# A change to a kernel

A Trainium2 kernel in raw Bass for eight cores. Each change is traced through the code before it is run; then its result is given, and at the end why.

## The inputs

From the reference program:

~~~python
D_MODEL = 1024
BATCH = 8
SEQ = 8192
DEPTH = 1
EPS = 1e-6
D_FF = 2816
A_WIDTH = 1024
A_GROUPS = 8
A_GROUP_DIM = A_WIDTH // A_GROUPS
A_CHUNK = 128
B_HEADS = 4
B_KEY_DIM = D_MODEL // 2
B_VAL_DIM = D_MODEL
B_HEAD_K = B_KEY_DIM // B_HEADS
B_HEAD_V = B_VAL_DIM // B_HEADS
B_GATE_RANK = 16
B_GATE_TAU = 16.0
B_CHUNK = 64
IN_SIZES = (A_WIDTH, A_WIDTH,
            B_KEY_DIM, B_KEY_DIM,
            B_VAL_DIM, B_VAL_DIM,
            B_GATE_RANK,
            2 * D_MODEL)
D_IN = sum(IN_SIZES)
kernel_name = "hybrid_gmlp_gla_macaron_block"
def setup_inputs(seed: int = 0) -> dict:
    key = jax.random.key(seed)
    ks = iter(jax.random.split(key, 32))
    L = DEPTH
    def w(shape, fan_in):
        return jax.random.normal(next(ks), shape, jnp.float32) * fan_in ** -0.5
    def gain(shape):
        return 1.0 + 0.1 * jax.random.normal(next(ks), shape, jnp.float32)
    def small(shape, scale):
        return scale * jax.random.normal(next(ks), shape, jnp.float32)
    return {
        "x": jax.random.normal(next(ks), (BATCH, SEQ, D_MODEL), jnp.float32),
        "ffn1_norm": gain((L, D_MODEL)),
        "ffn1_w_in": w((L, D_MODEL, 2 * D_FF), D_MODEL),
        "ffn1_w_out": w((L, D_FF, D_MODEL), D_FF),
        "mix_norm": gain((L, D_MODEL)),
        "w_in": w((L, D_MODEL, D_IN), D_MODEL),
        "b_gate": small((L, 2 * D_MODEL), 0.1),
        "a_ln_gain": gain((L, A_WIDTH)),
        "a_ln_bias": small((L, A_WIDTH), 0.02),
        "a_w_s": w((L, A_GROUPS, A_CHUNK, A_CHUNK), A_CHUNK),
        "a_b_s": gain((L, A_GROUPS, A_CHUNK)),
        "b_w_alpha": w((L, B_GATE_RANK, B_KEY_DIM), B_GATE_RANK),
        "b_b_alpha": small((L, B_KEY_DIM), 0.5),
        "b_head_norm": gain((L, B_HEADS, B_HEAD_V)),
        "w_proj_a": w((L, A_WIDTH, D_MODEL), A_WIDTH),
        "w_proj_b": w((L, B_VAL_DIM, D_MODEL), B_VAL_DIM),
        "w_o": w((L, D_MODEL, D_MODEL), D_MODEL),
        "ffn2_norm": gain((L, D_MODEL)),
        "ffn2_w_in": w((L, D_MODEL, 2 * D_FF), D_MODEL),
        "ffn2_w_out": w((L, D_FF, D_MODEL), D_FF),
        "final_norm": gain((D_MODEL,)),
    }
~~~

## The kernel

This version passes the check below. Parts that the changes do not touch are left out, as marked.

~~~python
import numpy as np
from contextlib import ExitStack
import concourse.bass as bass
import concourse.mybir as mybir
from concourse.bass_utils import run_bass_kernel_spmd
F32 = mybir.dt.float32
BF16 = mybir.dt.bfloat16
AF = mybir.ActivationFunctionType
ALU = mybir.AluOpType
AX = mybir.AxisListType
D = 1024
DFF = 2816
# ... lines 13 to 24 left out
SHARED = {
    "v_setup": ("zero", "negh", "smask_1", "wm", "ws_part", "nba", "tabA", "t_zero", "ident", "hgh"),
    "v_norm": ("sums_read", "rs_part", "rs_moved", "rs_sum", "rs_spread", "rstd"),
    "v_first": ("in_scaled", "in_gated", "row_a_scaled", "row_a_out"),
# ... lines 29 to 75 left out
def write_program(nc, es, S, n_pass):
# ... lines 77 to 130 left out
    CN = {"F1": 0, "MX": 8, "F2": 16, "FIN": 24}
# ... lines 132 to 204 left out
    def tensor_program(e):
        held = [None] * 8
        turn = [0]
        def bank(mm, key, freed):
            b = turn[0] % 8
            turn[0] += 1
# ... lines 211 to 260 left out
        def row_a(m, blk):
            u = ("F1A", "f1o", m)
            W = weights(u)
            b = bank("row_a", (blk, m), ("row_a_out", blk, m))
# ... lines 265 to 278 left out
        def decay_alr(blk, hi):
            b = bank("alr_mm", (blk,), ("alr4", blk))
            e.wait_ge(*S.at("norm_h", "MX", blk, 7))
# ... lines 282 to 346 left out
        def mixer(p, hi):
            uk, uq = (p, "mw", MW["k"]), (p, "mw", MW["q"])
            W = weights(uk)
            for h in range(4):
                b = bank("k_mm", (p, h), ("k_dec", p, h))
                for kc in range(8):
                    if h == 0:
                        e.wait_ge(*S.at("norm_h", "MX", p, kc))
# ... lines 355 to 362 left out
            tok_pair(p, hi, 0, ("vb0", "vb1"), "vb_mm", "vb")
# ... lines 364 to 367 left out
            tok_pair(p, hi, 1, ("vb0", "vb1"), "vb_mm", "vb")
# ... lines 369 to 372 left out
            tok_pair(p, hi, 2, ("vb0", "vb1"), "vb_mm", "vb")
            kv(p, 1)
            scores(p, 3)
            tok_pair(p, hi, 3, ("vb0", "vb1"), "vb_mm", "vb")
            kv(p, 2)
            tok_pair(p, hi, 0, ("va0", "va1"), "va_mm", "va")
            kv(p, 3)
            for s in range(1, 4):
                tok_pair(p, hi, s, ("va0", "va1"), "va_mm", "va")
# ... lines 382 to 424 left out
        def decay(blk, hi, i):
            if i == 0:
                decay_alr(blk, hi)
            elif blk == 1:
                decay_heads(blk, (i - 1,))
            elif i == 1:
# ... lines 431 to 471 left out
        for _ in range(8):
# ... lines 473 to 498 left out
        for p in range(n_pass):
# ... lines 500 to 503 left out
            elif p == 1:
# ... lines 505 to 508 left out
            elif p < LAST:
# ... lines 510 to 536 left out
    def scalar_program(e):
        table = [None]
        turn = [0]
# ... lines 540 to 543 left out
        taken = [None] * 4
        def temp(what, key, freed):
            i = turn[0] % 4
            turn[0] += 1
            if taken[i]:
                e.wait_ge(*S.at(*taken[i]))
            taken[i] = freed
# ... lines 551 to 566 left out
        def silu_a(blk, c):
            tables("silu")
            i = S.get("tp", blk, c)
            e.wait_ge(*S.at("in_scaled", blk, c))
            e.activation(out=ta[:, i, :], in_=ta[:, i, :], func=AF.Silu).then_inc(*S.up("in_silu", blk, c))
        def decay_head(blk, h):
            t = temp("dec", (blk, h), ("scan", blk, h))
# ... lines 574 to 579 left out
        def decay_exp(blk, h):
            tables("exp")
            e.wait_ge(*S.at("scan", blk, h))
# ... lines 583 to 585 left out
        def vb(p, s, half):
            e.wait_ge(*S.at("vb_mm", p, s, half))
            e.copy(out=vbm[:, 2 * s + half, :], in_=ps[S.get("bank", "vb_mm", p, s, half)][:]).then_inc(
# ... lines 589 to 598 left out
        def va(p, s, half):
            tables("gelu")
            e.wait_ge(*S.at("va_mm", p, s, half))
            e.activation(out=Gv(s, half), in_=ps[S.get("bank", "va_mm", p, s, half)][:], func=AF.Gelu).then_inc(
# ... lines 603 to 607 left out
        def head_scale(p):
# ... lines 609 to 612 left out
            elif p:
# ... lines 614 to 616 left out
            e.wait_ge(*S.at("ss_ln", p))
            e.activation(out=rs[:], in_=rs[:], func=AF.Exp, scale=-0.5).then_inc(*S.up("ss_rs", p))
            e.wait_ge(*S.at("ss_rs", p))
            if p < 2:
                return
            e.dma_start(out=rs_d, in_=rs[0:128:32, :]).then_inc(*S.dma("rs_out", p))
        def head_copy(p, h):
            for q in range(2):
                ins = e.copy(out=rh(h)[32 * q:32 * q + 32, :], in_=rs[32 * h:32 * h + 32, :])
            ins.then_inc(*S.up("rh_s", p, h))
        def head_spread(p):
            e.wait_ge(*S.at("rs_out", p))
            e.dma_start(out=EEf[:, 2048:4096], in_=rs_d.rearrange("h n -> (h n)").partition_broadcast(128)).then_inc(
                *S.dma("rh", p))
        def r_tanh(p, t):
            tile = temp("r", (p, t), ("og", p, t))
            tables("gelu", "silu")
            e.wait_ge(*S.at("r_mm", p, t))
            e.activation(out=tile, in_=ps[S.get("bank", "r_mm", p, t)][:], func=AF.Tanh, scale=0.5).then_inc(
                *S.up("r_tanh", p, t))
        def u_gelu(p, m):
            t = temp("u", (p, m), ("u", p, m))
            tables("gelu")
            e.wait_ge(*S.at("u_mm", p, m))
            e.activation(out=t, in_=ps[S.get("bank", "u_mm", p, m)][:], func=AF.Gelu).then_inc(*S.up("u_gelu", p, m))
        def g_tanh(p, m, br):
            t = temp("g", (p, m, br), ("merged", p, m))
            tables("gelu", "silu")
            e.wait_ge(*S.at("g_mm", p, m, br))
            e.activation(out=t, in_=ps[S.get("bank", "g_mm", p, m, br)][:], func=AF.Tanh,
                         bias=bgh[:, 8 * br + m:8 * br + m + 1], scale=0.5).then_inc(*S.up("g_tanh", p, m, br))
        def silu(f, blk, c):
            t = temp("f", (f, blk, c), ("gated", f, blk, c))
            tables("silu")
            e.wait_ge(*S.at("fa_mm", f, blk, c))
            e.activation(out=t, in_=ps[S.get("bank", "fa_mm", f, blk, c)][:], func=AF.Silu).then_inc(
                *S.up("silu", f, blk, c))
        def norm_squares(kind, blk):
            for c in range(8):
                if kind == "F1":
                    ready = (f"x{buf(blk)}{c // 2}", blk)
                elif kind == "MX":
                    ready = ("row_a_out", blk, c) if blk < 3 else ("x_ffn", "F1", blk, c)
                elif kind == "F2":
                    ready = ("x_mix", blk, c)
                else:
                    ready = ("x_ffn", "F2", blk, c)
                square(kind, blk, c, ready)
                yield
        for c in range(8):
            e.wait_ge(*S.at(f"xp0{c}"))
            if c > 3:
                e.wait_ge(*S.at("sum0", c - 4))
            e.activation(out=ta[:, c % 4, :].bitcast(BF16)[:, 0:512], in_=X[0][:, c, :], func=AF.Square).then_inc(
                *S.up("sq0", c))
        tables("exp")
        e.wait_ge(*S.at("sum0", 7))
        e.activation(out=rstd[:], in_=ps[S.get("bank", "sum0")][:], func=AF.Ln, bias=eps_c, scale=1.0 / D).then_inc(
            *S.up("ln0"))
        e.wait_ge(*S.at("ln0"))
        e.activation(out=rstd[:], in_=rstd[:], func=AF.Exp, scale=-0.5).then_inc(*S.up("rstd0"))
        for c in range(3):
            square("F1A", 1, c, (f"xp1{c}",))
        silu_a(0, 0)
        silu_a(0, 1)
        for c in range(3, 8):
            square("F1A", 1, c, (f"xp1{c}",))
        silu_a(1, 0)
        silu_a(1, 1)
        for c in range(3):
            square("F1A", 2, c, (f"x2{c // 2}", 2))
        silu_a(0, 2)
        silu_a(0, 3)
        for c in range(3, 8):
            square("F1A", 2, c, (f"x2{c // 2}", 2))
        for blk, j in [(1, 1), (0, 2), (2, 0), (2, 1), (1, 2), (2, 2)] + \
                [(blk, j) for j in range(3, 11) for blk in range(3)]:
            silu_a(blk, 2 * j)
# ... lines 695 to 701 stand in the diff
            decay_exp(0, h)
# ... lines 703 to 710 stand in the diff
                e.wait_ge(*S.at("t_zero"))
            e.wait_ge(*S.at("q_dec", p, 0))
            e.copy(out=Sbf(0), in_=Tst[:].rearrange("p h n -> p (h n)")).then_inc(*S.up("sbf", p, 0, 3))
            vb(p, 0, 0)
# ... lines 715 to 730 stand in the diff
                va(p, s, 1)
            for t in range(8):
                o_square(p, t)
                r_tanh(p, t)
            head_scale(p)
            if p >= 2:
                fill = norm_squares("F1", p + 1) if not last else norm_squares("F2", p - 1)
            for m in range(8):
                if early and m < 4:
                    head_copy(p, m)
                u_gelu(p, m)
                if not early and m == 0:
                    head_spread(p)
            for m in range(8):
                g_tanh(p, m, 0)
                g_tanh(p, m, 1)
                next(fill, None)
                next(fill, None)
                if p == 0 and m >= 5:
                    decay_head(1, m - 5)
                    decay_exp(1, m - 5)
            if p == 0:
                decay_head(1, 3)
                decay_exp(1, 3)
                continue
            if p == 1:
                silu("F2", 0, 0)
                for c in range(1, NF):
                    silu("F2", 0, c)
                    if c == 1:
                        fill = norm_squares("MX", 2)
                    next(fill, None)
                    next(fill, None)
                nxt = 2
            elif not last:
                fill = norm_squares("F2", p - 1)
                for c in range(NF):
                    silu("F1", p + 1, c)
                    if c > 0:
                        next(fill, None)
                        next(fill, None)
                for _ in norm_squares("MX", p + 1):
                    pass
                for c in range(NF):
                    silu("F2", p - 1, c)
                nxt = p + 1
            else:
                fill = norm_squares("F2", p)
                silu("F2", p - 1, 0)
                for c in range(1, NF):
                    silu("F2", p - 1, c)
                    next(fill, None)
                    next(fill, None)
                for _ in norm_squares("FIN", p - 1):
                    pass
                for c in range(NF):
                    silu("F2", p, c)
                break
            fill = norm_squares("FIN", p - 1)
            next(fill)
            for h in range(4):
                decay_head(nxt, h)
                decay_exp(nxt, h)
                next(fill)
            for _ in fill:
                pass
        x = X[buf(LAST)]
        for m in range(4):
            square("END", LAST, m, ("x_ffn", "F2", LAST, m))
        for half in range(2):
            tk = slice(half * 256, half * 256 + 256)
            for m in range(4, 8):
                t = temp("end", (half, m), ("end_add", half, m))
                e.wait_ge(*S.at("x_end", half, m))
                e.activation(out=t[:, 0:256], in_=x[:, m, tk], func=AF.Square).then_inc(*S.up("end_square", half, m))
            tables("exp")
            e.wait_ge(*S.at("end_sum", half))
            e.activation(out=rstd[:, tk], in_=ps[S.get("bank", "end_sum", half)][:, 0:256], func=AF.Ln, bias=eps_c,
                         scale=1.0 / D).then_inc(*S.up("end_ln", half))
            e.wait_ge(*S.at("end_ln", half))
            e.activation(out=rstd[:, tk], in_=rstd[:, tk], func=AF.Exp, scale=-0.5).then_inc(*S.up("end_rstd", half))
    def vector_program(e):
        fill = [iter(())]
        norms = [0]
        tp = [0]
        def step(n=1):
            for _ in range(n):
                next(fill[0], None)
        def flush():
            for _ in fill[0]:
                pass
        def sq_add(kind, blk, c):
            e.wait_ge(*S.at("square", kind, blk, c))
            if c > 1:
                e.wait_ge(*S.at("sq_add", kind, blk, c - 1))
            e.tensor_tensor(out=acc[:], in0=acc[:], in1=tq[:, c % 2, :], op=ALU.add).then_inc(
                *S.up("sq_add", kind, blk, c))
        def sums_to_pool(kind, blk, t):
            n = norms[0]
            norms[0] += 1
            R = rq[:, 0:64]
            e.wait_ge(*S.at("sq_add", kind, blk, 7))
            e.transpose(out=t, in_=acc[:]).then_inc(*S.up("sums_read", n))
            e.wait_ge(*S.at("sums_read", n))
            e.tensor_reduce(out=R[:, 0:16], in_=t.rearrange("p (t n) -> p t n", t=16), axis=AX.X,
                            op=ALU.add).then_inc(*S.up("rs_part", n))
            e.wait_ge(*S.at("rs_part", n))
            for q in range(1, 4):
                ins = e.tensor_copy(out=R[0:32, 16 * q:16 * q + 16], in_=R[32 * q:32 * q + 32, 0:16])
            ins.then_inc(*S.up("rs_moved", n))
            e.wait_ge(*S.at("rs_moved", n))
            e.tensor_reduce(out=rq[0:32, 64:80], in_=R[0:32, :].rearrange("p (q t) -> p t q", q=4), axis=AX.X,
                            op=ALU.add).then_inc(*S.up("rs_sum", kind, blk))
        def scale_from_pool(kind, blk, t):
            e.wait_ge(*S.at("rs_pow", kind, blk))
            for q in range(1, 4):
                ins = e.tensor_copy(out=rq[32 * q:32 * q + 32, 64:80], in_=rq[0:32, 64:80])
            ins.then_inc(*S.up("rs_spread", kind, blk))
            e.wait_ge(*S.at("rs_spread", kind, blk))
            e.transpose(out=t.rearrange("p (t n) -> p t n", t=16),
                        in_=rq[:, 64:80].unsqueeze(2).to_broadcast([128, 16, 32])).then_inc(*S.up("rstd", kind, blk))
        def norm(kind, blk, hi=None):
            x = X[buf(blk)]
            for c in range(1, 8):
                sq_add(kind, blk, c)
                yield
            sums_to_pool(kind, blk, rstd[:])
            yield
            yield
            yield
            scale_from_pool(kind, blk, rstd[:])
            yield
            e.wait_ge(*S.at("rstd", kind, blk))
            for c in range(8):
                dst = x[:, c, :] if hi is None else H[hi][:, c, :]
                e.scalar_tensor_tensor(out=dst, in0=x[:, c, :], scalar=cols[:, CN[kind] + c:CN[kind] + c + 1],
                                       in1=rstd[:], op0=ALU.mult, op1=ALU.mult).then_inc(*S.up("norm_h", kind, blk, c))
                if hi is not None or c % 2:
                    yield
        def raw_h(blk, c, arrived):
            e.wait_ge(*S.at(*arrived))
            e.tensor_scalar(out=Hx[blk][:, c, :], in0=X[blk][:, c, :], scalar1=cols[:, c:c + 1], scalar2=None,
                            op0=ALU.mult).then_inc(*S.up("raw_h", blk, c))
        def cast_piece(j, c):
            e.wait_ge(*S.at(f"wf{c}", j))
            e.tensor_copy(out=ring[:, j, 512 * c:512 * c + 512], in_=EEf[:, 512 * c:512 * c + 512]).then_inc(
                *S.up("w_cast", j, c))
        def in_scale(blk, c):
            i = tp[0] % 4
            tp[0] += 1
            S.put(("tp", blk, c), i)
            e.wait_ge(*S.at("in_a", blk, c))
            e.tensor_tensor(out=ta[:, i, :], in0=ps[S.get("bank", "in_a", blk, c)][:], in1=rs0[blk],
                            op=ALU.mult).then_inc(*S.up("in_scaled", blk, c))
        def in_gate(blk, c):
            e.wait_ge(*S.at("in_silu", blk, c))
            e.wait_ge(*S.at("in_b", blk, c))
# ... lines 888 to 894 stand in the diff
                            op=ALU.mult).then_inc(*S.up("row_a_scaled", blk, m))
            e.wait_ge(*S.at("row_a_scaled", blk, m))
            e.scalar_tensor_tensor(out=X[blk][:, m, :], in0=ta[:, i, :], scalar=0.5, in1=X[blk][:, m, :],
                                   op0=ALU.mult, op1=ALU.add).then_inc(*S.up("row_a_out", blk, m))
        def alr_copy(blk):
            e.wait_ge(*S.at("alr_mm", blk))
            e.tensor_copy(out=alr4, in_=ps[S.get("bank", "alr_mm", blk)][:]).then_inc(*S.up("alr4", blk))
            e.wait_ge(*S.at("alr4", blk))
            e.tensor_tensor(out=alr4[0:32, :], in0=alr4[0:32, :], in1=alr4[32:64, :], op=ALU.add)
            e.tensor_tensor(out=alr4[64:96, :], in0=alr4[64:96, :], in1=alr4[96:128, :], op=ALU.add).then_inc(
                *S.up("alr2", blk))
            e.wait_ge(*S.at("alr2", blk))
            e.tensor_tensor(out=alr[0:32, :], in0=alr4[0:32, :], in1=alr4[64:96, :], op=ALU.add).then_inc(
                *S.up("alr1", blk))
            e.wait_ge(*S.at("alr1", blk))
            for h in range(1, 4):
                ins = e.tensor_copy(out=alr[32 * h:32 * h + 32, :], in_=alr[0:32, :])
            ins.then_inc(*S.up("alr", blk))
        def scan(blk, h):
            e.wait_ge(*S.at("dec_ln", blk, h))
            e.tensor_tensor_scan(out=E2(h), data0=smask[:], data1=ta[:, S.get("ta", "dec", blk, h), :], initial=0.0,
                                 op0=ALU.mult, op1=ALU.add).then_inc(*S.up("scan", blk, h))
        def chunk_decay(blk, h):
            e.wait_ge(*S.at("e1", blk, h))
            e.tensor_copy(out=dcol[:, 4 * h:4 * h + 4],
                          in_=E1(h).rearrange("p (s n) -> p s n", s=4)[:, :, 127]).then_inc(*S.up("dcol", blk, h))
        def x_row(done, mm, mmkey, dst):
            e.wait_ge(*S.at(mm, *mmkey))
            e.scalar_tensor_tensor(out=dst, in0=ps[S.get("bank", mm, *mmkey)][:], scalar=0.5, in1=dst,
                                   op0=ALU.mult, op1=ALU.add).then_inc(*S.up(*done))
        def gated(f, blk, c):
            e.wait_ge(*S.at("silu", f, blk, c))
            e.wait_ge(*S.at("fb_mm", f, blk, c))
            e.tensor_tensor(out=Bt[:, c, :], in0=ps[S.get("bank", "fb_mm", f, blk, c)][:],
                            in1=ta[:, S.get("ta", "f", f, blk, c), :], op=ALU.mult).then_inc(
                                *S.up("gated", f, blk, c))
        def score_mask(p, s):
            e.wait_ge(*S.at("sc_mm", p, s))
            e.tensor_tensor(out=scm(s).rearrange("p (h n) -> p h n", h=4),
                            in0=ps[S.get("bank", "sc_mm", p, s)][:].rearrange("p (h n) -> p h n", h=4),
                            in1=mask1[:].unsqueeze(1).to_broadcast([128, 4, 128]), op=ALU.mult).then_inc(
                                *S.up("scm", p, s))
        def state(p, s):
            for h in range(4):
                if h % 2 == 0:
                    e.wait_ge(*S.at("kv_mm", p, s, h // 2))
                e.wait_ge(*S.at("sbf", p, s, h if s else 3))
                sc = 1.0 if s == 0 else dcol[:, 4 * h + s - 1:4 * h + s]
                o = (h % 2) * 256
                e.scalar_tensor_tensor(out=Tst[:, h, :], in0=Tst[:, h, :], scalar=sc,
                                       in1=ps[S.get("bank", "kv_mm", p, s, h // 2)][:, o:o + 256],
                                       op0=ALU.mult, op1=ALU.add).then_inc(*S.up("t_new", p, s, h))
        def ln_stats(p, s):
            for half in range(2):
                e.wait_ge(*S.at("va", p, s, half))
                ins = e.bn_stats(out=bn6(s)[:, 6 * half:6 * half + 6], in_=Gv(s, half))
            ins.then_inc(*S.up("bn", p, s))
            e.wait_ge(*S.at("bn", p, s))
            e.bn_aggr(out=mv(s), in_=bn6(s)).then_inc(*S.up("mv", p, s))
        def ln_apply(p, s):
            e.wait_ge(*S.at("ln_pow", p, s))
            e.tensor_scalar(out=uT[:, :, tok(s)], in0=G2(s).rearrange("p (g n) -> p g n", g=8),
                            scalar1=mv(s)[:, 0:1], scalar2=mv(s)[:, 1:2], op0=ALU.subtract,
                            op1=ALU.mult).then_inc(*S.up("ln", p, s))
        def r_gated(p, t):
            tile = ta[:, S.get("ta", "r", p, t), :]
            e.wait_ge(*S.at("r_tanh", p, t))
            e.scalar_tensor_tensor(out=tile, in0=tile, scalar=1.0, in1=ps[S.get("bank", "r_mm", p, t)][:], op0=ALU.add,
                                   op1=ALU.mult).then_inc(*S.up("r_gated", p, t))
            e.wait_ge(*S.at("r_gated", p, t))
            e.wait_ge(*S.at("o_sq", p, t))
            e.wait_ge(*S.at("ln", p, t // 2))
            e.tensor_tensor(out=Gt(t), in0=ps[S.get("bank", "o_mm", p, t)][:], in1=tile, op=ALU.mult).then_inc(
                *S.up("og", p, t))
        def head_copies(p):
            e.wait_ge(*S.at("ss_rs", p))
            for h in range(4):
                for q in range(2, 4):
# ... lines 973 to 1007 left out
        def mix_rows(p):
            for m in range(8):
                x_row(("x_mix", p, m), "wo_mm", (p, m), X[buf(p)][:, m, :])
                step()
# ... lines 1012 to 1048 left out
        scale_from_pool("F1A", 2, rs0[2])
        e.wait_ge(*S.at("rstd", "F1A", 2))
        for blk, j in [(0, 2), (2, 0), (2, 1), (1, 2), (2, 2)] + [(blk, j) for j in range(3, 11) for blk in range(3)]:
            for c in (2 * j, 2 * j + 1):
                in_scale(blk, c)
                in_gate(blk, c)
        def constants():
            e.memset(smask[:], 1.0).then_inc(*S.up("smask_1"))
            e.wait_ge(*S.at("smask_1"))
            e.memset(smask[:].rearrange("p (s n) -> p s n", s=4)[:, :, 0:1], 0.0)
            e.wait_ge(*S.at("c_walr"))
            e.tensor_copy(out=walr[:].rearrange("p k n -> p (k n)"), in_=walr_st)
            e.wait_ge(*S.at("c_wal"))
            e.tensor_copy(out=wal4[:], in_=wal_st)
            e.wait_ge(*S.at("c_umask"))
            e.tensor_copy(out=mask1[:], in_=u_st)
            e.tensor_copy(out=ident[:, 0:1], in_=u_st[:, 0:1])
            e.tensor_tensor(out=ident[:, 1:128], in0=u_st[:, 1:128], in1=u_st[:, 0:127], op=ALU.subtract).then_inc(
                *S.up("ident"))
            e.tensor_scalar(out=hgh, in0=cols[:, CN_HG:CN_HG + 8], scalar1=0.5, scalar2=None, op0=ALU.mult).then_inc(
                *S.up("hgh"))
            e.tensor_scalar(out=bgh, in0=cols[:, CN_BG:CN_BG + 16], scalar1=0.5, scalar2=None, op0=ALU.mult)
            e.tensor_scalar(out=nba, in0=cols[:, CN_BA:CN_BA + 4], scalar1=-1.0, scalar2=None, op0=ALU.mult).then_inc(
                *S.up("nba"))
            yield
            e.wait_ge(*S.at("c_wst"))
            e.tensor_tensor(out=wm.rearrange("p (g n) -> p g n", g=8), in0=wst.rearrange("p (g n) -> p g n", g=8),
                            in1=u_st.unsqueeze(1).to_broadcast([128, 8, 128]), op=ALU.mult).then_inc(*S.up("wm", 0))
            e.wait_ge(*S.at("wm", 0))
            e.tensor_copy(out=WsTm[:].rearrange("p g n -> p (g n)"), in_=wm)
            for part in range(3):
                if part:
                    e.wait_ge(*S.at("wm", part))
                e.tensor_copy(out=ws_parts[part], in_=wm).then_inc(*S.up("ws_part", part))
                if part < 2:
                    e.wait_ge(*S.at("ws_part", part))
                    e.tensor_tensor(out=wm, in0=wm, in1=ws_parts[part], op=ALU.subtract).then_inc(
                        *S.up("wm", part + 1))
                yield
            e.wait_ge(*S.at("ws_sum"))
            e.wait_ge(*S.at("c_bs"))
            for g in range(8):
                ins = e.scalar_tensor_tensor(
                    out=tabA[:, g, :], in0=ps[S.get("bank", "ws_sum", g // 4)][:, (g % 4) * 128:(g % 4) * 128 + 128],
                    scalar=cols[:, CN_LB + g:CN_LB + g + 1], in1=tabA[:, g, :], op0=ALU.mult, op1=ALU.add)
            ins.then_inc(*S.up("tabA"))
            yield
        made = constants()
        for m in range(5):
            for blk in range(3):
                row_a(m, blk)
            next(made, None)
            if m > 0:
                sq_add("MX", 0, m)
        for m in (5, 6, 7):
            row_a(m, 0)
            sq_add("MX", 0, m)
        def rest(kind, blk, hi):
            x = X[buf(blk)]
            sums_to_pool(kind, blk, rstd[:])
            yield
            scale_from_pool(kind, blk, rstd[:])
            e.wait_ge(*S.at("rstd", kind, blk))
            yield
            for c in range(8):
                e.scalar_tensor_tensor(out=H[hi][:, c, :], in0=x[:, c, :],
                                       scalar=cols[:, CN[kind] + c:CN[kind] + c + 1], in1=rstd[:], op0=ALU.mult,
                                       op1=ALU.mult).then_inc(*S.up("norm_h", kind, blk, c))
            yield
        fill[0] = rest("MX", 0, 0)
        step()
        row_a(5, 1)
        step()
        step()
        row_a(5, 2)
        row_a(6, 1)
        row_a(6, 2)
        for _ in made:
# ... lines 1127 to 1138 stand in the diff
            if p == 0:
                fill[0] = norm("MX", 1, 1)
            elif p == 1:
                fill[0] = norm("F2", 0, 1 - hp)
            for h in range(4):
                e.wait_ge(*S.at("k_mm", p, h))
# ... lines 1145 to 1157 stand in the diff
            state(p, 0)
            score_mask(p, 2)
            step(2)
            state(p, 1)
            score_mask(p, 3)
            step(2)
            state(p, 2)
            step()
            ln_stats(p, 0)
            state(p, 3)
            ln_apply(p, 0)
            for s in range(1, 4):
                step(2)
                ln_stats(p, s)
                ln_apply(p, s)
            flush()
            for t in range(8):
                r_gated(p, t)
            for m in range(8):
                spatial(p, m)
                if early and m == 0:
                    head_copies(p)
                u_gated(p, m)
                if m > 2:
                    o_scaled(p, m - 3)
            for t in range(5, 8):
                o_scaled(p, t)
            if p >= 2:
                fill[0] = norm("F1", p + 1, 1 - hp) if not last else norm("F2", p - 1, 1 - hp)
            for m in range(8):
                branch(p, m, 0)
                step(2)
                branch(p, m, 1)
                merge(p, m)
                step(2 if m > 3 else 0)
                if p == 0 and m == 3:
                    alr_copy(1)
                if p == 0 and m >= 5:
                    scan(1, m - 5)
                    chunk_decay(1, m - 5)
            flush()
            if p == 0:
                scan(1, 3)
                chunk_decay(1, 3)
                mix_rows(0)
                hp = 1
                continue
            if p == 1:
                gated("F2", 0, 0)
                mix_rows(1)
                fill[0] = norm("MX", 2, hp)
                for c in range(1, NF):
                    gated("F2", 0, c)
                    step(2)
                flush()
                prev, nxt, hn = 0, 2, hp
            elif not last:
                gated("F1", p + 1, 0)
                mix_rows(p)
                fill[0] = norm("F2", p - 1, hp)
                for c in range(1, NF):
                    gated("F1", p + 1, c)
                    step(2)
                flush()
                fill[0] = norm("MX", p + 1, 1 - hp)
                for m in range(8):
                    x_row(("x_ffn", "F1", p + 1, m), "row_mm", ("F1", p + 1, m), X[buf(p + 1)][:, m, :])
                    if m > 0:
                        step()
                for c in range(NF):
                    gated("F2", p - 1, c)
                    step(2)
                flush()
                prev, nxt = p - 1, p + 1
                hp = 1 - hp
            else:
                gated("F2", p - 1, 0)
                mix_rows(p)
                fill[0] = norm("F2", p, hp)
                for c in range(1, NF):
                    gated("F2", p - 1, c)
                    step(2)
                flush()
                fill[0] = norm("FIN", p - 1)
                for m in range(8):
                    x_row(("x_ffn", "F2", p - 1, m), "row_mm", ("F2", p - 1, m), X[buf(p - 1)][:, m, :])
                    if m > 0:
                        step()
                for c in range(NF):
                    gated("F2", p, c)
                    step(2)
                flush()
                break
            fill[0] = norm("FIN", prev)
            for m in range(8):
# ... lines 1253 to 1255 left out
                if 2 <= m <= 5:
                    scan(nxt, m - 2)
                    chunk_decay(nxt, m - 2)
                    step()
# ... lines 1260 to 1270 left out
                if m > 4:
                    end_add(e, half, m - 1)
            end_add(e, half, 7)
        for half in range(2):
            tk = slice(half * 256, half * 256 + 256)
            e.wait_ge(*S.at("end_rstd", half))
            for c in range(8):
                e.scalar_tensor_tensor(out=x[:, c, tk], in0=x[:, c, tk], scalar=cols[:, 24 + c:25 + c],
                                       in1=rstd[:, tk], op0=ALU.mult, op1=ALU.mult).then_inc(*S.up("end_h", half, c))
    def end_add(e, half, m):
        tk = slice(half * 256, half * 256 + 256)
        t = ta[:, S.get("ta", "end", half, m), 0:256]
        e.wait_ge(*S.at("end_square", half, m))
        if half == 0 and m == 4:
            e.wait_ge(*S.at("sq_add", "END", LAST, 3))
        if m > 4:
            e.wait_ge(*S.at("end_add", half, m - 1))
        if m < 7:
            e.tensor_tensor(out=acc[:, tk], in0=acc[:, tk], in1=t, op=ALU.add).then_inc(*S.up("end_add", half, m))
        else:
            ins = e.tensor_tensor(out=tq[:, half, :].bitcast(BF16)[:, 0:256], in0=acc[:, tk], in1=t, op=ALU.add)
            ins.then_inc(*S.up("end_add", half, 7))
            S.same(("end_sq", half), ("end_add", half, 7))
    def gpsimd_program(e):
        convs = [("mw", j) for j in range(20)] + [("f2i", j) for j in range(11)] + [("f2o", j) for j in range(8)]
        made = [0]
        def convert(n, *after):
            for _ in range(n):
                if made[0] == len(convs):
                    return
                i = made[0]
                kind, j = convs[i]
                made[0] += 1
                e.wait_ge(*S.at(*after))
                if i >= 8:
                    e.wait_ge(*S.at("cv", *convs[i - 8]))
                w = w_src[kind].shape[-1]
                ins = e.dma_start(out=w_scr[kind][j][:, 0:w], in_=w_src[kind][j])
                ins.then_inc(*S.dma(f"cv{i % 8}", i))
                S.same(("cv", kind, j), (f"cv{i % 8}", i))
        def cast_load(i):
            u = units[i]
            n = w_src[u[1]].shape[-1]
            s = i % NRING
            if i >= NRING:
                e.wait_ge(*S.at("unit", *units[i - NRING]))
                e.wait_ge(*S.at("kept", *units[i - NRING]))
            e.dma_start(out=ring[:, s, 0:n], in_=w_src[u[1]][u[2]]).then_inc(*S.dma(f"wc{s}", i))
            S.same(("w_in",) + u, (f"wc{s}", i))
        def row_scale(kind, blk):
            r = rq[0:32, 64:80]
            e.wait_ge(*S.at("rs_sum", kind, blk))
            e.tensor_scalar(out=r, in0=r, scalar1=1.0 / D, scalar2=EPS, op0=ALU.mult, op1=ALU.add).then_inc(
                *S.up("rs_mean", kind, blk))
            e.wait_ge(*S.at("rs_mean", kind, blk))
            e.tensor_tensor(out=r, in0=r, in1=negh[0:32, :], op=ALU.pow).then_inc(*S.up("rs_pow", kind, blk))
        def inv_sqrt(ap, add, n, ready, done):
            e.wait_ge(*S.at(*ready))
            e.tensor_scalar(out=ap, in0=ap, scalar1=add, scalar2=None, op0=ALU.add).then_inc(*S.up("var_eps", *done))
            e.wait_ge(*S.at("var_eps", *done))
            e.tensor_tensor(out=ap, in0=ap, in1=negh[:, 0:n], op=ALU.pow).then_inc(*S.up(*done))
        e.wait_ge(*S.at("negh"))
        row_scale("F1A", 1)
        e.wait_ge(*S.at("in_b", 0, 3))
        cast_load(2)
        cast_load(3)
        row_scale("F1A", 2)
        for j in range(11):
            convert(1, "in_b", 2, 2 * j + 1)
            cast_load(j + 4)
        for m in range(5):
            if 15 + m < 19:
                e.wait_ge(*S.at("row_a", 2, m))
                cast_load(15 + m)
            convert(1, "row_a", 2, m)
        row_scale("MX", 0)
        convert(1, "row_a", 2, 5)
        convert(1, "row_a", 2, 6)
# ... lines 1349 to 1363 stand in the diff
                e.tensor_scalar(out=Tst[:, h, :], in0=Tst[:, h, :], scalar1=dcol[:, 4 * h + 3:4 * h + 4], scalar2=1.0,
                                op0=ALU.mult, op1=ALU.mult).then_inc(*S.up("t_scaled", p, h))
            for s in range(1, 4):
                inv_sqrt(mv(s)[:, 1:2], EPS, 1, ("mv", p, s), ("ln_pow", p, s))
            if early:
                convert(1, "r_mm", p, 1)
            if early:
                convert(1, "u_mm", p, 0)
                for m in (0, 3, 5):
                    convert(1, "pb_mm", p, m)
            if p == 1:
                convert(1, "fb_mm", "F2", 0, 1)
                convert(1, "fb_mm", "F2", 0, 4)
                row_scale("MX", 2)
                for c in (9, 13, 17, 20):
                    convert(1, "fb_mm", "F2", 0, c)
            elif p > 1 and not last:
                row_scale("F1", p + 1)
                row_scale("F2", p - 1)
                row_scale("MX", p + 1)
            elif last:
                row_scale("F2", p - 1)
                row_scale("F2", p)
                row_scale("FIN", p - 1)
    def sync_program(e):
        at_ = [0]
        def keep(i):
            u = units[i]
            n = w_src[u[1]].shape[-1]
            if i < 2:
                e.wait_ge(*S.at("w_cast", i, 7))
            else:
                e.wait_ge(*S.at("w_in", *u))
            e.dma_start(out=w_scr[u[1]][u[2]][:, 0:n], in_=ring[:, i % NRING, 0:n]).then_inc(
                *S.dma(f"ws{i % NRING}", i))
            S.same(("kept",) + u, (f"ws{i % NRING}", i))
        seen = set()
        def load_to(*upto):
            while at_[0] <= place[upto]:
                i = at_[0]
                at_[0] += 1
                u = units[i]
                n = w_src[u[1]].shape[-1]
                old = units[i - NRING]
                e.wait_ge(*S.at("unit", *old))
                if old[0] == "F1A":
                    e.wait_ge(*S.at("kept", *old))
                if u[1:] not in seen:
                    seen.add(u[1:])
                    if u[1] in ("f1i", "f1o"):
                        e.wait_ge(*S.at("kept", "F1A", u[1], u[2]))
                    else:
                        e.wait_ge(*S.at("cv", u[1], u[2]))
                e.dma_start(out=ring[:, i % NRING, 0:n], in_=w_scr[u[1]][u[2]][:, 0:n]).then_inc(
                    *S.dma(f"w{i % NRING}", i))
                S.same(("w_in",) + u, (f"w{i % NRING}", i))
        def load_x(blk):
            for q in range(4):
                if blk > 2:
                    e.wait_ge(*S.at(f"y{buf(blk)}{q}", blk - 3))
                e.dma_start(out=X[buf(blk)][:, 2 * q:2 * q + 2, :].rearrange("p c n -> p (c n)"),
                            in_=x_d[blk, q]).then_inc(*S.dma(f"x{buf(blk)}{q}", blk))
                S.same((f"x{buf(blk)}{q}", blk), (f"x{buf(blk)}{q}", blk))
        def store_y(blk):
            for q in range(4):
                e.wait_ge(*S.at("norm_h", "FIN", blk, 2 * q + 1))
                e.dma_start(out=y_d[blk, q], in_=X[buf(blk)][:, 2 * q:2 * q + 2, :].rearrange("p c n -> p (c n)")
                            ).then_inc(*S.dma(f"y{buf(blk)}{q}", blk))
        e.dma_start(out=cols[:], in_=cols_d).then_inc(*S.dma("c_cols"))
        for c in range(8):
            e.dma_start(out=X[0][:, c, :], in_=x_d[0, c // 2, :, (c % 2) * T:(c % 2) * T + T]).then_inc(
                *S.dma(f"xp0{c}"))
            e.dma_start(out=EEf[:, 512 * c:512 * c + 512], in_=wf_d[0, c]).then_inc(*S.dma(f"wf{c}", 0))
        for c in range(8):
            e.dma_start(out=X[1][:, c, :], in_=x_d[1, c // 2, :, (c % 2) * T:(c % 2) * T + T]).then_inc(
                *S.dma(f"xp1{c}"))
        load_x(2)
        e.dma_start(out=tabA[:].rearrange("p g n -> p (g n)"), in_=bs_d).then_inc(*S.dma("c_bs"))
# ... lines 1442 to 1489 left out
def build_nc(n_tok=SEQ):
    assert n_tok % T == 0 and n_tok // T >= 4
    known = None
    for _ in range(2):
# ... lines 1494 to 1506 left out
def make_in_maps(inputs, n_tok=SEQ, n_cores=8):
# ... lines 1508 to 1536 left out
    for name in MW_NAMES:
        if name in starts:
            mix.append(_tiles(win, starts[name] + ar(512)))
        elif name[0] == "g":
# ... lines 1541 to 1543 left out
        elif name[0] == "p":
# ... lines 1545 to 1583 left out
~~~

## The check

Each version is built for the chip and then run in the instruction-level simulator with its race detector on. The run must end, and the outputs must be finite and agree with the reference within bounds. A version can fail by a data race, a semaphore race, a deadlock, NaN or inf, wrong values, a read of memory that it has not written, or a refusal by the build. The simulator fills memory that was never written with NaN and refuses most reads of bytes that still belong to an earlier tile. The race detector takes semaphore waits and drains, with what follows from them, as order. Queue order serves between TensorE's matmuls and transposes, except in the row-tile case below; on another engine it does not order a compute instruction's write after an earlier compute instruction's read, whatever the distance. It also counts as data races, when nothing orders them, two engines on one PSUM bank and 32-partition quadrant, reads included; two matmuls from different row tiles of one tiling mode into one bank and quadrant; and two Pool instructions in which different Q7 cores both read or both write the same 16 partitions, the cores being counted from each operand's start partition. A wait on an engine's compute instruction covers its earlier compute instructions. Most reads of SBUF or PSUM bytes last written under another tensor's name are refused, padding included.

## Change 1, to the kernel above

~~~diff
--- before.py
+++ after.py
@@ -695,7 +695,8 @@
             silu_a(blk, 2 * j + 1)
         for c in range(8):
             square("MX", 0, c, ("row_a_out", 0, c))
-        taken[:] = [("row_a_out", 2, 7)] * 4
+        taken[:] = [("row_a_out", 2, 7)] * 2 + [("row_a_out", 2, 4)] * 2
+        turn[0] = 2
         for h in range(4):
             decay_head(0, h)
         for h in range(4):
@@ -703,8 +704,6 @@
         for p in range(n_pass):
             early, last = p < 2, p == LAST
             fill = norm_squares("MX", 1) if p == 0 else norm_squares("F2", 0) if p == 1 else iter(())
-            for _ in fill:
-                pass
             if p > 0:
                 e.wait_ge(*S.at("t_scaled", p - 1, 3))
             else:
@@ -715,16 +714,24 @@
             vb(p, 0, 1)
             k_copy(p, 0)
             k_copy(p, 1)
+            next(fill, None)
+            next(fill, None)
             vb(p, 1, 0)
             vb(p, 1, 1)
             k_copy(p, 2)
             k_copy(p, 3)
+            next(fill, None)
+            next(fill, None)
             state(p, 0)
             vb(p, 2, 0)
             vb(p, 2, 1)
+            next(fill, None)
+            next(fill, None)
             state(p, 1)
             vb(p, 3, 0)
             vb(p, 3, 1)
+            next(fill, None)
+            next(fill, None)
             state(p, 2)
             for s in range(4):
                 va(p, s, 0)
@@ -888,7 +895,7 @@
             e.tensor_tensor(out=hid[blk][c], in0=ps[S.get("bank", "in_b", blk, c)][:],
                             in1=ta[:, S.get("tp", blk, c), :], op=ALU.mult).then_inc(*S.up("in_gated", blk, c))
         def row_a(m, blk):
-            i = tp[0] % 4
+            i = tp[0] % (4 if m < 5 else 2)
             tp[0] += 1
             e.wait_ge(*S.at("row_a", blk, m))
             e.tensor_tensor(out=ta[:, i, :], in0=ps[S.get("bank", "row_a", blk, m)][:], in1=rs0[blk],
@@ -1127,12 +1134,12 @@
             pass
         alr_copy(0)
         row_a(7, 1)
+        scan(0, 0)
+        scan(0, 1)
         row_a(7, 2)
+        scan(0, 2)
+        scan(0, 3)
         e.memset(Tst[:].rearrange("p h n -> p (h n)"), 0.0).then_inc(*S.up("t_zero"))
-        for h in range(4):
-            scan(0, h)
-        for h in range(4):
-            chunk_decay(0, h)
         hp = 0
         for p in range(n_pass):
             early, last = p < 2, p == LAST
@@ -1145,13 +1152,18 @@
                 e.wait_ge(*S.at("e2", p, h))
                 e.tensor_tensor(out=kp(h), in0=ps[S.get("bank", "k_mm", p, h)][:], in1=E2(h), op=ALU.mult).then_inc(
                     *S.up("k_dec", p, h))
-                step()
+                if not early:
+                    step()
             for h in range(4):
+                if p == 0:
+                    chunk_decay(0, h)
                 e.wait_ge(*S.at("q_mm", p, h))
                 e.scalar_tensor_tensor(out=qo(h), in0=ps[S.get("bank", "q_mm", p, h)][:], scalar=QSCALE, in1=E1(h),
                                        op0=ALU.mult, op1=ALU.mult).then_inc(*S.up("q_dec", p, h))
-                step()
-            step(2)
+                if not early:
+                    step()
+            if not early:
+                step(2)
             score_mask(p, 0)
             score_mask(p, 1)
             step(2)
@@ -1349,15 +1361,15 @@
         convert(1, "dec_mm", 0, 3)
         for p in range(n_pass):
             early, last = p < 2, p == LAST
-            if p == 0:
-                row_scale("MX", 1)
-            elif p == 1:
-                row_scale("F2", 0)
+            if early:
+                convert(1, "vb_mm", p, 1, 1)
+                if p == 0:
+                    row_scale("MX", 1)
+                else:
+                    row_scale("F2", 0)
+                convert(1, "va_mm", p, 0, 1)
             else:
                 row_scale("FIN", p - 2)
-            if early:
-                convert(1, "vb_mm", p, 1, 1)
-                convert(1, "va_mm", p, 0, 1)
             inv_sqrt(mv(0)[:, 1:2], EPS, 1, ("mv", p, 0), ("ln_pow", p, 0))
             for h in range(4):
                 e.wait_ge(*S.at("t_new", p, 3, h))
~~~

### Trace

1. Hunks in order.
 - Scalar, `taken`: slots 0 and 1 of `ta` guarded by `("row_a_out", 2, 7)`, slots 2 and 3 by `("row_a_out", 2, 4)`, and `turn[0] = 2`.
 - Scalar, pass head: the loop that drained `fill` is gone.
 - Scalar, `vb`/`k_copy`/`state` stretch: four pairs of `next(fill, None)` are added, so the squares run two at a time (`tq`, `acc`).
 - Vector `row_a`: slot index is `tp[0] % 2` for `m >= 5`.
 - Vector setup: `scan(0, h)` moves around `row_a(7, 2)`, and `chunk_decay(0, h)` leaves the setup.
 - Vector pass head: no `step()` in the k and q loops for early passes; `chunk_decay(0, h)` enters the q loop at p = 0.
 - GpSimd pass head: for early passes `row_scale` sits between the two `convert` calls.

2. `ta` slots. `in_scale` runs 3 × 22 = 66 times in all. If every call goes through the printed body, the fifteen calls with m = 0..4 use `tp` 66..80. The last three are (4,0) in slot 2, (4,1) in slot 3 and (4,2) in slot 0. From `tp` = 81: (5,0) slot 1, (6,0) slot 0, (7,0) slot 1, (5,1) slot 0, (5,2) slot 1, (6,1) slot 0, (6,2) slot 1, (7,1) slot 0, (7,2) slot 1. Slots 2 and 3 are last read by (4,0) and (4,1), both ahead of `row_a_out` (2,4).
 `decay_head(0, 0)` and `(0, 1)` therefore take slots 2 and 3 safely, and heads 2 and 3 take slots 0 and 1 after (2,7).

3. Does a two-slot rotation leave a Vector write unordered after an earlier Vector read? Call number k waits on its own `row_a_scaled`, which covers the earlier `row_a_out` of k−1. The scaled write of k+1, into the slot of k−1, is issued after that wait. The rotation is ordered for the first trip (81 after 77), a middle one (84 after 82) and the last (89 after 87).

4. Can the moved scans block `row_a(7, 2)`? `scan(0, 0)` and `scan(0, 1)` need `dec_ln` of heads 0 and 1, whose `temp` guards need only (2,4). Head 2 on Scalar waits for (2,7), which Vector reaches after those two scans. Nothing printed makes a cycle here. The placement of `dec_mm` on TensorE and the storage behind `E2` stand in left-out lines, so this step can go no further.

5. `chunk_decay(0, h)` in the q loop. It waits on `e1`, and `dcol` is read by `state(p, s)` for s ≥ 1. The Trainium skill (VectorE page) warns that a same-engine read-after-write is not made safe by the drain. Heads 0..3 of `dcol` precede `q_dec(0, 3)` on Vector. `score_mask` then waits for `sc_mm`, a product that takes the four heads of `qo`. The left-out `scores` body holds the exact wait, but the semaphore path through `q_dec` is the evident cover.

6. Scalar squares against Vector adds, p = 0, with `norm("MX", 1, 1)`. Squares 0 and 1 follow `k_copy(p, 1)`; 2 and 3 precede Scalar `state(p, 0)`; 4 and 5 precede `state(p, 1)`; 6 and 7 precede `state(p, 2)`. Vector's adds 1, 2 precede `state(p, 0)`, adds 3, 4 precede `state(p, 1)`, adds 5, 6 precede `state(p, 2)`, and add 7 follows it. Each square that reuses a `tq` half needs an add two indices lower, and that add is earlier on Vector than the state update for which Scalar goes on to wait. No cycle shows between these two engines in the printed lines.

7. The generator is now counted against the Vector stream. `norm` yields once after each `sq_add` for c = 1..7, so seven `next` calls give the seven adds. The eighth call runs `sums_to_pool`, the only place where `("rs_sum", kind, blk)` is raised for this norm.
 Steps for p = 0 after the change: none in the k loop, none in the q loop, and none from `if not early: step(2)`. Then come `step(2)` after `score_mask(p, 1)`, `step(2)` after `score_mask(p, 2)`, `step(2)` after `score_mask(p, 3)`, and `step()` after `state(p, 2)`. That is 2 + 2 + 2 + 1 = 7, which ends exactly on `sq_add` 7.
 Next on Vector come `ln_stats(p, 0)`, `state(p, 3)` and `ln_apply(p, 0)`. The eighth step is the first one of `step(2)` in the loop with s = 1, after `ln_apply(p, 0)`.
 Before the change 4 + 4 + 2 = 10 steps preceded `score_mask(p, 0)`, so `rs_sum` was raised long before `ln_apply`.

8. What does `ln_apply(p, 0)` need? It opens with `e.wait_ge(*S.at("ln_pow", p, s))` for s = 0. The event `("ln_pow", p, 0)` is raised by GpSimd in `inv_sqrt(mv(0)[:, 1:2], EPS, 1, ("mv", p, 0), ("ln_pow", p, 0))`.
 The GpSimd order in the changed pass head is `convert(1, "vb_mm", p, 1, 1)`, then `row_scale("MX", 1)`, then `convert(1, "va_mm", p, 0, 1)`, then that `inv_sqrt`.
 `row_scale` opens with `e.wait_ge(*S.at("rs_sum", kind, blk))`. GpSimd thus holds at `rs_sum` for ("MX", 1), which Vector raises only after `ln_apply(0, 0)`, while `ln_apply(0, 0)` holds at `ln_pow` for (0, 0), which GpSimd raises only after `row_scale`.

9. Could another path break that cycle? `flush()` stands after the s loop, still later on Vector. No `step()` is in `state`, `score_mask`, `ln_stats` or `ln_apply`. `inv_sqrt` for s = 1..3 is later still on GpSimd. The wait of `row_scale` is a sequencer wait in program order on its own engine's stream; the Trainium skill's overview gives each engine one instruction stream with its own program counter. Neither side can pass its wait on any schedule. For p = 1 the same count holds with `norm("F2", 0, 1 - hp)`, but p = 0 stops first.

10. Weighing. The slot rotation of steps 2 and 3 holds, and the `E2` and `dcol` moves depend partly on left-out lines without a shown fault. The cycle of step 8 consists only of printed lines and is certain on every schedule. The forecast is that Vector stops at `ln_apply(0, 0)` and GpSimd at `row_scale("MX", 1)`, and the run never ends.

Verdict before the run: it deadlocks (chance of passing: 3 in 100).

### Result

The version deadlocked.

~~~text
DeadlockException: Deadlock detected!
simulate(): machine quiescent with 5 timeline(s) still parked — deadlock:
  Core 0: DVE waits for PL, PL waits for DVE.
  Core 0: DVE is stuck at I-44621 (EventSemaphore, just before kernel.py:963): p_pow (Sem203) is 6 and must be >= 10. PL I-54976 (TensorScalarPtr, kernel.py:1335) would add 1, but comes 1 instruction after I-54975, where PL is stuck; 245 more instructions would add to it.
  Core 0: PL is stuck at I-54975 (EventSemaphore, just before kernel.py:1335): v_norm (Sem176) is 18 and must be >= 22. DVE I-44624 (StreamTranspose, kernel.py:840) would add 1, but comes 3 instructions after I-44621, where DVE is stuck; 353 more instructions would add to it.
  Core 0: PE is stuck at I-2354 (EventSemaphore, just before kernel.py:335): og (Sem132) is 0 and must be >= 1. DVE I-44677 (TensorTensor, kernel.py:974) would add 1, but comes 56 instructions after I-44621, where DVE is stuck; 127 more instructions would add to it.
  Core 0: ACT is stuck at I-37046 (EventSemaphore, just before kernel.py:606): t_attn (Sem123) is 20 and must be >= 21. PE I-2362 (Matmult, kernel.py:336) would add 1, but comes 8 instructions after I-2354, where PE is stuck; 379 more instructions would add to it.
  Core 0: SP is stuck at I-55780 (EventSemaphore, just before kernel.py:1429): r_mm (Sem131) is 4 and must be >= 8. PE I-2372 (Matmult, kernel.py:224) would add 1, but comes 18 instructions after I-2354, where PE is stuck; 123 more instructions would add to it.
~~~

## Trying a fix

Steps 7 to 9 found this cycle. DVE's p_pow 6 of 10 is the `ln_pow` wait of `ln_apply(0, 0)`; PL's v_norm 18 of 22 is the `rs_sum` wait of `row_scale("MX", 1)`. A repair must issue the eighth step before `ln_apply(p, 0)`; pass 1 needs it too.

~~~diff
--- before.py
+++ after.py
@@ -1175,5 +1175,5 @@
             step(2)
             state(p, 2)
-            step()
+            step(2 if early else 1)
             ln_stats(p, 0)
             state(p, 3)
~~~

In both early passes the count becomes 2 + 2 + 2 + 2 = 8, so `sums_to_pool` raises `rs_sum` before `ln_stats(p, 0)`, and GpSimd reaches `inv_sqrt`. The new step waits only for add 7 and Vector's own events. Later passes keep their count. The remaining risk is a race that the deadlock hid, chiefly in the moved scans, whose `E2` storage is not printed; the run already got past them, so a pass is likely. Chance of passing: 87 in 100.

The patched version passed the check.

The pass confirms that the eighth step ahead of `ln_stats(p, 0)` ends the deadlock and that the check finds no second fault behind it; the patched version was not run on a chip. It cures the fault and keeps every hunk of the change. It gives up the late place of `sums_to_pool`, in both early passes. The "must" of the try is too strong: raising `ln_pow` for s = 0 ahead of `row_scale` on GpSimd would also break this cycle, with the eighth step left where it was. That is untested, as is pass 1 alone.

## Why change 1 failed

The code's waits decide the case: two instruction streams that each wait for an event the other raises later never move. Before the change, the ten steps ahead of `score_mask(p, 0)` kept `rs_sum` clear of `ln_apply(p, 0)`. A chip would hang as well: the hang page lists unsatisfiable semaphore waits as a cause (not run).

The trace in hindsight. The trace reached the real cause, and steps 7 and 8 decided it. Recounted, 2 + 2 + 2 + 1 = 7 and the removed 4 + 4 + 2 = 10 both hold, as do the slot numbers. Steps 4 and 5 rested on left-out lines (the placing of `dec_mm`, the storage behind `E2`, the body of `scores`). The trace named no second fault, and the pass of the patched version, which changes one step line only, settles those doubts for the checker; it settles nothing about the chip.

To carry over. When a change removes or moves `step()` calls of a generator that raises a semaphore, count the calls left before each wait on the same engine that another engine satisfies only after its own wait on that semaphore.
